# A change to a kernel

A Trainium2 kernel in Tile. Each change is traced through the code before it is run; then its result is given, and at the end why.

## The inputs

From the reference program:

~~~python
D_MODEL = 1024
BATCH = 1
SEQ = 1024
DEPTH = 2
GRID_W = 64
CTX_LEN = 256
HEAD_DIM = 64
D_CONV = 512
CONV_K = 31
NA_HEADS = 8
NA_MAX_ROWS = 8
NA_COLS = 16
WA_HEADS = 8
WA_KV_HEADS = 2
WA_WINDOW = 128
WA_BLOCK = 128
ROPE_BASE = 10000.0
EPS = 1e-6
D_NA = NA_HEADS * HEAD_DIM
D_WA = WA_HEADS * HEAD_DIM
D_WA_KV = WA_KV_HEADS * HEAD_DIM
SPLIT_SIZES = (2 * D_CONV, D_CONV, D_NA, D_NA, D_NA, D_NA, D_WA, D_WA_KV, D_WA_KV, D_WA, 3 * D_MODEL)
D_IN = sum(SPLIT_SIZES)
SPLIT_POINTS = tuple(int(v) for v in np.cumsum(SPLIT_SIZES)[:-1])
SPLIT_STARTS = (0,) + SPLIT_POINTS
kernel_name = 'hybrid_conv_natten_swa_prefix_dit_block'
_drawn_inputs = setup_inputs
def setup_inputs(seed: int = 0) -> dict:
    key = jax.random.key(seed)
    ks = jax.random.split(key, 24)
    L = DEPTH
    def nrm(k, shape, s):
        return jax.random.normal(k, shape, jnp.float32) * s
    return {
        'x': nrm(ks[0], (BATCH, SEQ, D_MODEL), 1.0),
        'c': nrm(ks[1], (BATCH, D_MODEL), 1.0),
        'ctx': nrm(ks[2], (BATCH, CTX_LEN, D_MODEL), 1.0),
        'c_ctx': nrm(ks[3], (D_MODEL,), 1.0),
        'norm_g': 1.0 + nrm(ks[4], (L, D_MODEL), 0.02),
        'w_ada': nrm(ks[5], (L, D_MODEL, 3 * D_MODEL), 0.5 * D_MODEL ** -0.5),
        'b_ada': nrm(ks[6], (L, 3 * D_MODEL), 0.02),
        'w_in': nrm(ks[7], (L, D_MODEL, D_IN), D_MODEL ** -0.5),
        'conv_w': nrm(ks[8], (L, CONV_K, D_CONV), CONV_K ** -0.5),
        'conv_b': nrm(ks[9], (L, D_CONV), 0.02),
        'cln_g': 1.0 + nrm(ks[10], (L, D_CONV), 0.02),
        'cln_b': nrm(ks[11], (L, D_CONV), 0.02),
        'w_proj_a': nrm(ks[12], (L, D_CONV, D_MODEL), D_CONV ** -0.5),
        'na_q_norm': 1.0 + nrm(ks[13], (L, HEAD_DIM), 0.02),
        'na_k_norm': 1.0 + nrm(ks[14], (L, HEAD_DIM), 0.02),
        'na_rpb': nrm(ks[15], (L, NA_HEADS, 2 * NA_MAX_ROWS - 1, 2 * NA_COLS - 1), 0.1),
        'w_proj_b': nrm(ks[16], (L, D_NA, D_MODEL), D_NA ** -0.5),
        'wa_q_norm': 1.0 + nrm(ks[17], (L, HEAD_DIM), 0.02),
        'wa_k_norm': 1.0 + nrm(ks[18], (L, HEAD_DIM), 0.02),
        'wa_sink': nrm(ks[19], (L, WA_HEADS), 1.0),
        'w_proj_c': nrm(ks[20], (L, D_WA, D_MODEL), D_WA ** -0.5),
        'w_o': nrm(ks[21], (L, D_MODEL, D_MODEL), D_MODEL ** -0.5),
    }
def setup_inputs(seed=0):
    import zlib
    import numpy as np
    out = dict(_drawn_inputs(seed))
    spreads = {}
    factors = {'ctx': 4.247,
     'norm_g': 8.0,
     'b_ada': 5.991,
     'conv_b': 8.0,
     'cln_g': 8.0,
     'cln_b': 8.0,
     'na_q_norm': 8.0,
     'na_k_norm': 8.0,
     'na_rpb': 8.0,
     'wa_q_norm': 8.0,
     'wa_k_norm': 8.0,
     'wa_sink': 8.0}
    for name, (base, spread) in spreads.items():
        noise = np.random.default_rng([zlib.crc32(name.encode()), seed]).standard_normal(out[name].shape)
        drawn = base * np.exp(spread * noise) if base else spread * noise
        out[name] = jnp.asarray(drawn.astype(out[name].dtype))
    for name, factor in factors.items():
        out[name] = (out[name] * factor).astype(out[name].dtype)
    return out
~~~

## The kernel

This version passes the check below. Parts that the changes do not touch are left out, as marked.

~~~python
from contextlib import ExitStack
import numpy as np
import concourse.bass as bass
import concourse.tile as tile
from concourse import mybir
from concourse._compat import with_exitstack
F32 = mybir.dt.float32
F32R = mybir.dt.float32r
I32 = mybir.dt.int32
AF = mybir.ActivationFunctionType
ALU = mybir.AluOpType
AX = mybir.AxisListType
PSUM = bass.MemoryType.PSUM
DRAM = bass.MemoryType.DRAM
L = 2
D = 1024
S = 1024
NC = 256
T = S + NC
EPS = 1e-6
# ... lines 21 to 27 stand in the diff
ORDER = ("u1", "u2", "u3", "u4", "g0", "u5", "g1", "g2", "g3")
WF = 4
RF = 2
# ... lines 31 to 37 stand in the diff
KC = 8
UW = 384
UC = 320
TAPS = 31
CPAD = 15
VP = 8
GROUPS = ((0, 512), (512, 512), (1024, 256))
@with_exitstack
def hybrid_block_kernel(
    ctx: ExitStack,
    tc: tile.TileContext,
    xT, cc, w_ada, b_ada, norm_g, wU, wG, wF, wP, wO,
    conv_w, conv_b, cln_g, cln_b,
    na_gain, wa_gain, na_bias, wa_sink, wa_mask, rope, ident_in,
    out,
    dbg=None,
    stop=None,
):
# ... lines 56 to 58 left out
    const = ctx.enter_context(tc.tile_pool(name="const", bufs=1))
    hpool = ctx.enter_context(tc.tile_pool(name="hpool", bufs=1))
    ps_mm = ctx.enter_context(tc.tile_pool(name="ps_mm", bufs=2, space=PSUM))
    ps_s = ctx.enter_context(tc.tile_pool(name="ps_s", bufs=1, space=PSUM))
    ps_t = ctx.enter_context(tc.tile_pool(name="ps_t", bufs=1, space=PSUM))
    ps_pv = ctx.enter_context(tc.tile_pool(name="ps_pv", bufs=1, space=PSUM))
    ps_tr = ctx.enter_context(tc.tile_pool(name="ps_tr", bufs=1, space=PSUM))
    dram = ctx.enter_context(tc.tile_pool(name="dram", bufs=1, space=DRAM))
    c_t = const.tile([128, KC, 2], F32, name="c_t")
    nc.sync.dma_start(out=c_t, in_=cc)
    ident = const.tile([128, 128], F32, name="ident")
    nc.sync.dma_start(out=ident, in_=ident_in)
    ones = const.tile([128, 128], F32, name="ones")
    nc.vector.memset(ones, 1.0)
    sc_t = const.tile([128, KC, 2], F32, name="sc_t")
    nc.scalar.activation(sc_t, c_t, AF.Tanh, scale=0.5)
    nc.vector.tensor_scalar(sc_t, sc_t, 0.5, 0.5, ALU.mult, ALU.add)
    nc.vector.tensor_tensor(sc_t, sc_t, c_t, ALU.mult)
    small = ctx.enter_context(tc.tile_pool(name="small", bufs=1))
    sp = ctx.enter_context(tc.tile_pool(name="sp", bufs=1))
    x1_d = dram.tile([KC, 128, T], F32, name="x1_d")
    glu_d = dram.tile([4, 128, T], F32, name="glu_d")
    cv_d = dram.tile([4, 128, T], F32, name="cv_d")
    mg_d = {br: dram.tile([KC, 128, T], F32, name=f"mg_{br}_d") for br in "abc"}
    act_d = {br: dram.tile([4, 128, T], F32, name=f"act_{br}_d") for br in "abc"}
    v_d = [[dram.tile([T, 256 if u < 4 else 128], F32, name=f"v_d{l}{u}") for u in range(6)] for l in range(L)]
    qk_d = [[dram.tile([T, 256 if u < 4 else UC], F32, name=f"qk_d{l}{u}") for u in range(6)] for l in range(L)]
    def dump(name, ap):
        if dbg is not None and name in dbg:
            nc.sync.dma_start(out=dbg[name], in_=ap)
    def rsqrt(pool, v, y, tag, bufs):
        shape = list(v.shape)
        a = pool.tile(shape, F32, tag=tag, bufs=bufs, name="rs_a")
        nc.vector.tensor_scalar(a.bitcast(I32), v.bitcast(I32), 1, None, ALU.logical_shift_right)
        nc.vector.tensor_scalar(y.bitcast(I32), a.bitcast(I32), -1, 0x5F3759DF - (1 << 31), ALU.mult, ALU.add)
        for _ in range(3):
            nc.vector.scalar_tensor_tensor(a, y, 0.5, v, ALU.mult, ALU.mult)
            nc.vector.tensor_tensor(a, a, y, ALU.mult)
            nc.vector.scalar_tensor_tensor(y, a, 1.5, y, ALU.subtract, ALU.mult)
    mods = []
    for l in range(L):
        m = const.tile([128, 24, 2], F32, name=f"mod{l}")
        mods.append(m)
    def load_layer_consts(l):
        t = {}
        def ld(nm, src, shape):
            t[nm] = const.tile(shape, F32, tag="lc_" + nm, bufs=2, name=f"lc_{nm}{l}")
            nc.sync.dma_start(out=t[nm], in_=src)
        ld("b_ada", b_ada[l], [128, 24])
        ld("norm_g", norm_g[l], [128, KC])
        yield t
        ld("conv_w", conv_w[l], [128, 4, TAPS])
        ld("conv_b", conv_b[l], [128, 4])
        ld("cln_g", cln_g[l], [128, 4])
        ld("cln_b", cln_b[l], [128, 4])
        ld("na_gain", na_gain[l], [128, 2])
        ld("sink", wa_sink[l], [128, 8])
        nc.vector.tensor_scalar(t["conv_b"], t["conv_b"], 2.0, None, ALU.mult)
        nc.vector.tensor_scalar(t["cln_g"], t["cln_g"], 0.25, None, ALU.mult)
        nc.vector.tensor_scalar(t["cln_b"], t["cln_b"], 0.5, None, ALU.mult)
        nc.vector.tensor_scalar(t["sink"], t["sink"], -1.0, None, ALU.mult)
        t["kg"] = const.tile([128, 1], F32, tag="lc_kg", bufs=2, name=f"kg{l}")
        nc.vector.scalar_tensor_tensor(
            t["kg"], t["na_gain"][:, 0:1], 0.125, t["na_gain"][:, 1:2], ALU.mult, ALU.mult
        )
    def ada_wide(l, lc, pool):
        src = w_ada[l].rearrange("(k p) n -> p k n", p=128)
        g = const.tile([128, KC, 2], F32, tag="gcol", name=f"gcol{l}")
        def turn(j0, row):
            pt = ps_tr.tile([128, 512], F32, tag="tr", name="ada_pt")
            for j in range(2):
                nc.tensor.transpose(pt[:, 2 * j:2 * j + 2], row[:, j * 128:(j + 1) * 128], ident[0:2, 0:2])
            nc.vector.tensor_tensor(
                mods[l][:, j0:j0 + 2, :], pt[:, 0:4].rearrange("p (j c) -> p j c", c=2),
                lc["b_ada"][:, j0:j0 + 2, None].to_broadcast([128, 2, 2]), ALU.add,
            )
            if j0 >= 8:
                gain_cols(l, lc, g, j0 - 8, 2)
        last = None
        for q in range(4):
            for j0 in (2 * q, 8 + 2 * q):
                ps = mm_tile("ada_ps")
                for k0 in range(0, KC, 4):
                    w = pool.tile([128, 4, 256], F32, tag="ada", bufs=6, name="w_ada_t")
                    nc.sync.dma_start(out=w, in_=src[:, k0:k0 + 4, j0 * 128:j0 * 128 + 256])
                    for k in range(4):
                        nc.tensor.matmul(
                            ps[0:2, 0:256], lhsT=sc_t[:, k0 + k, :], rhs=w[:, k, :],
                            start=(k0 + k == 0), stop=(k0 + k == KC - 1)
                        )
                row = pool.tile([2, 256], F32, tag="ada_r", bufs=2, name="ada_row")
                nc.vector.tensor_copy(row, ps[0:2, 0:256])
                if last is not None:
                    turn(*last)
# ... lines 153 to 190 stand in the diff
            lc["norm_g"][:, k0:k0 + nk, None].to_broadcast([128, nk, 2]), ALU.add, ALU.mult
        )
    def split_tiles(gi):
        n = GROUPS[gi][1]
        hh = hpool.tile([128, KC, n], F32R, tag=f"hh{gi}", name=f"hh{gi}")
        hl = hpool.tile([128, KC, n], F32R, tag=f"hl{gi}", name=f"hl{gi}")
        return hh, hl
# ... lines 198 to 204 stand in the diff
                return
            sq = self.pool.tile([128, 512], F32, tag="t", bufs=3, name="sq")
            nc.scalar.activation(sq[:, 0:self.n], x, AF.Square)
            nc.vector.tensor_tensor(self.acc, self.acc, sq[:, 0:self.n], ALU.add)
        def steps(self, l, xt, g):
            n, gi, pool = self.n, self.gi, self.pool
            nb = n // 128
            ps = ps_tr.tile([128, 512], F32, tag="tr", name="ss_ps")
            for j in range(nb):
                nc.tensor.matmul(
                    ps[:, j:j + 1], lhsT=self.acc[:, j * 128:(j + 1) * 128], rhs=ones[:, 0:1], start=True, stop=True
                )
            v = small.tile([128, 4], F32, tag="nv", bufs=2, name="n_var")[:, 0:nb]
            r = small.tile([128, 4], F32, tag="nr", bufs=2, name="n_rstd")[:, 0:nb]
            nc.vector.tensor_scalar(v, ps[:, 0:nb], 1.0 / D, EPS, ALU.mult, ALU.add)
            rsqrt(small, v, r, "na", 2)
            dg = pool.tile([128, 512], F32, tag="t", bufs=3, name="diag")
            for j in range(nb):
                nc.gpsimd.tensor_scalar(dg[:, j * 128:(j + 1) * 128], ident, r[:, j:j + 1], 1.0, ALU.mult, ALU.mult)
            yield
            ps = ps_tr.tile([128, 512], F32, tag="tr", name="sr_ps")
            nc.tensor.matmul(ps[:, 0:n], lhsT=ones, rhs=dg[:, 0:n], start=True, stop=True)
            nc.scalar.activation(self.acc, ps[:, 0:n], AF.Copy)
# ... lines 228 to 231 left out
            for k in range(KC):
                nc.vector.tensor_tensor(xt[:, k, :], xt[:, k, :], self.acc, ALU.mult)
                nc.gpsimd.tensor_scalar(
                    xt[:, k, :], xt[:, k, :], g[:, k, ci:ci + 1], mods[l][:, k, ci:ci + 1], ALU.mult, ALU.add
# ... lines 236 to 239 left out
    def unit_weights(src, pa):
        n = src.shape[2]
        ws = []
        for k in range(KC):
            raw = pa.tile([128, UW], F32, tag="ru", bufs=RU, name="ru")
            nc.sync.dma_start(out=raw[:, 0:n], in_=src[:, k, :])
# ... lines 246 to 248 left out
            ws.append(w)
        return ws
    def wa_rope(v, t, pool, tab):
# ... lines 252 to 258 left out
        for e in range(2):
            cs, sn = tab[:, 8 if e else t, 0, :], tab[:, 8 if e else t, 1, :]
            nc.gpsimd.tensor_tensor(a1, vv[:, :, e], cs[:, None, None, :].to_broadcast(bc), ALU.mult)
            nc.gpsimd.tensor_tensor(a2, vv[:, :, e], sn[:, None, None, :].to_broadcast(bc), ALU.mult)
            nc.gpsimd.tensor_tensor(vv[:, :, e, 0], a1[:, :, 0], a2[:, :, 1], ALU.subtract)
            nc.gpsimd.tensor_tensor(vv[:, :, e, 1], a1[:, :, 1], a2[:, :, 0], ALU.add)
    def project_unit(l, u, h, pa, st, ws=None):
        na = u < 4
        nh = 4 if na else 5
        nqk = 64 * nh
        if ws is None:
# ... lines 270 to 275 left out
        late = []
        def send():
            while late:
                dst, src = late.pop(0)
                nc.sync.dma_start(out=dst, in_=src)
        for t in range(10):
# ... lines 282 to 285 left out
            c0 = 0 if full else (128 if na else 256)
# ... lines 287 to 313 left out
            nv = 2 if na else 1
            pv = ps[:, nqk:UW].rearrange("p (a d) -> p a d", d=64)
# ... lines 316 to 327 left out
        ps = ps_tr.tile([128, 512], F32, tag="tr", name="t_ps")
# ... lines 329 to 342 left out
    def build_head(l, st, u, pb, half, na, kload=None, qload=None, scale=None):
        rstd = st[u]
        nqt = 10 if l == 0 else 8
        src = qk_d[l][u].rearrange("(t p) c -> p t c", p=128)
        parts = []
        if kload:
# ... lines 349 to 359 left out
            def turn_k(gi):
# ... lines 361 to 363 left out
                ps, hi, lo = ordered(na, gi, ps[:, 0:n], kh, kl)
# ... lines 365 to 381 left out
        def turn_q(gi):
            o, n = GROUPS[gi]
            ps, hi, lo = ordered(na, gi, transposed(nmq, gi, na)[64 * half:64 * half + 64, 0:n], qt[0:64], qt[64:128])
# ... lines 385 to 388 left out
        for n, (norm, _, gi) in enumerate(parts):
# ... lines 390 to 436 left out
    def wa_tiles(l, head, st, lc, pb, hs, mask_t):
        kk, qt = hs["kk"], hs["qt"]
        src = v_d[l][4 + head // 4].rearrange("(t p) c -> p t c", p=128)
# ... lines 440 to 443 left out
        wv = st["wv"]
        dst = act_d["c"][head // 2][64 * (head % 2):64 * (head % 2) + 64]
        sink = lc["sink"][:, head:head + 1]
        for n2 in range(5 if l == 0 else 4):
            pair = [None, dst[:, n2 * 256:(n2 + 1) * 256].rearrange("p (g x) -> p g x", g=2), False]
            for i in range(2):
                n = 2 * n2 + i
                if n < 8:
                    b0, b1 = max(n - 1, 0), min(n + 2, 8)
                    w = (b1 - b0) * 128
                    for b in range(b0, b1):
                        if b not in wv:
                            wv[b] = pb.tile([128, 128], F32R, tag="vp", bufs=VP, name="wv")
# ... lines 457 to 467 left out
    class Tile:
# ... lines 469 to 473 left out
        def scores(self):
            w, pb, k0 = self.w, self.pb, self.b0 * 128
# ... lines 476 to 508 left out
        def turn(self):
# ... lines 510 to 513 left out
            self.pt = self.pb.tile([128, 5, 2, 128], F32R, tag="pt", bufs=2, name="pt")
# ... lines 515 to 517 left out
        def values(self):
            if self.idx == 0:
                self.pair[0] = new_pv()
            pv = self.pair[0][:, self.idx].rearrange("p b c -> p (b c)")
            for c in range(self.nch):
                nc.tensor.matmul(
                    pv, lhsT=self.vlist[c], rhs=self.pt[:, c].rearrange("p i q -> p (i q)"),
# ... lines 525 to 528 left out
    def combine(pv, dst, na, pb):
# ... lines 530 to 537 left out
        if na:
            o = o.rearrange("p g (i x) -> p i g x", i=2)
            b, e = [v.rearrange("p i (g x) -> p i g x", g=2) for v in (b, e)]
        nc.gpsimd.tensor_tensor(o, b, e, ALU.add)
        flush()
        unsent.append((dst, ob[0:64]))
    unsent = []
    def flush():
        while unsent:
            dst, src = unsent.pop()
            nc.sync.dma_start(out=dst, in_=src)
    def new_pv():
        t = ps_pv.tile([128, 512], F32, tag="pv", name="pv")
        return t.rearrange("p (a b c) -> p a b c", a=2, b=2)
    def load_w(src, pw, eng=nc.gpsimd):
        n = src.shape[1]
        raw = pw.tile([128, 4, 128], F32, tag="rf", bufs=RF, name="rf")
        nc.sync.dma_start(out=raw[:, 0:n, :], in_=src)
        w = pw.tile([128, 2, 4, 128], F32R, tag="wf", bufs=WF, name="wf")
# ... lines 557 to 559 left out
    def load_block(src, pw, eng=(nc.gpsimd, nc.gpsimd)):
        return chunks_of([load_w(src[:, 4 * i:4 * i + 4, :], pw, eng[i]) for i in range(2)])
    def run(gen):
        for _ in gen:
            pass
    class Fill:
        def __init__(self):
            self.items = []
            self.debt = 0.0
            self.done = set()
        def add(self, name, gen):
            self.items.append((name, gen))
        def pull(self, ns):
            self.debt += ns
            while self.debt > 0 and self.items:
                self.step()
            if not self.items:
                self.debt = 0.0
        def step(self):
            try:
                self.debt -= next(self.items[0][1])
            except StopIteration:
                self.done.add(self.items.pop(0)[0])
        def finish(self, name):
            while any(n == name for n, _ in self.items):
                self.step()
            self.debt = 0.0
# ... lines 587 to 598 left out
    def mm_tile(name):
        return ps_mm.tile([128, 512], F32, tag="mm", name=name)
    flip = [0]
    def s_tile(name):
        flip[0] ^= 1
        if flip[0]:
            return ps_s.tile([128, 1024], F32, tag="s", name=name)
        return ps_t.tile([128, 1024], F32, tag="t", name=name)
    def glu(l, c, h, pa, ngr):
        ws = unit_weights(wG[l, c], pa)
        yield SWITCH_NS
        for gi in range(ngr):
            o, n = GROUPS[gi]
            pg = mm_tile("glu_g")
            yield from product(lambda k, b: ws[k][:, b, 0:128], KC, h[gi], n, pg)
            yield 3 * max(n / 2.4, 107)
            pvv = mm_tile("glu_v")
            yield from product(lambda k, b: ws[k][:, b, 128:256], KC, h[gi], n, pvv)
            for i in range(0, n, 256):
                t = pa.tile([128, UC], F32, tag="stg", bufs=2, name="glu_t")[:, 0:256]
                nc.scalar.activation(t, pg[:, i:i + 256], AF.Tanh, scale=0.5)
# ... lines 620 to 639 stand in the diff
        odd = None
        for k in range(1, TAPS):
            tap = lc["conv_w"][:, c, k:k + 1]
# ... lines 643 to 698 stand in the diff
        yield from product(w, KC, h[gi], n, ps)
        nc.scalar.activation(t, ps[:, 0:n], AF.Tanh, scale=0.5)
        nc.vector.scalar_tensor_tensor(t, t, 1.0, ps[:, 0:n], ALU.add, ALU.mult)
        yield 3 * max(n / 2.4, 107)
    def gated(br, c, gi, t, ov, og):
        o, n = GROUPS[gi]
        a0, a1 = t, ov[:, 0:n]
        if br == "b" and gi < 2:
            a0 = a0.rearrange("p (r b c) -> p r b c", r=8, b=8)
            a1 = a1.rearrange("p (b r c) -> p r b c", b=8, r=8)
        nc.gpsimd.tensor_tensor(a0, a0, a1, ALU.mult)
        nc.scalar.activation(og[gi][0][:, c, :], t, AF.Copy)
        nc.gpsimd.tensor_tensor(og[gi][1][:, c, :], t, f32(og[gi][0][:, c, :]), ALU.subtract)
    def gated_tiles(po, ngr):
        og = []
        for gi in range(ngr):
            n = GROUPS[gi][1]
            og.append((
                po.tile([128, 4, n], F32R, tag=f"ogh{gi}", name=f"ogh{gi}"),
                po.tile([128, 4, n], F32R, tag=f"ogl{gi}", name=f"ogl{gi}"),
            ))
        return og
    I0 = {"a": 0, "b": 4, "c": 8}
    J0 = {"a": 12, "b": 20, "c": 28}
    class Pace:
        def __init__(self, gen, share):
            self.gen, self.share, self.credit = gen, share, 0.0
        def pull(self, ns):
            self.credit += ns * self.share
            while self.credit > 0:
                cost = next(self.gen, None)
                if cost is None:
                    self.credit = -1e12
                else:
                    self.credit -= cost
        def finish(self):
            run(self.gen)
    def along(gen, side):
# ... lines 737 to 749 stand in the diff
            for gi in range(ngr):
                o, n = GROUPS[gi]
                flip ^= 1
                ps = s_tile("mg_ps") if merges.wide and flip else mm_tile("mg_ps")
                yield from product(w, KC, h[gi], n, ps)
# ... lines 755 to 769 stand in the diff
            if c < 3:
                ws.append(load_block(wF[l, I0[br] + c + 1], pw))
            for gi in range(ngr):
                o, n = GROUPS[gi]
                ov = px.tile([128, 544], F32, tag="cv", bufs=1, name="ov")
                nc.sync.dma_start(out=ov[:, 0:n], in_=act_d[br][c][:, o:o + n])
# ... lines 776 to 782 stand in the diff
                wps.append(chunks_of([load_w(wP[l, pi, f + 2], pw)]))
            for gi in range(ngr):
# ... lines 785 to 791 stand in the diff
                    nc.vector.scalar_tensor_tensor(y[gi][:, f, :], t[:, 0:n], 1.0, pp[:, 0:n], ALU.add, ALU.mult)
                else:
                    nc.vector.scalar_tensor_tensor(t[:, 0:n], t[:, 0:n], 1.0, pp[:, 0:n], ALU.add, ALU.mult)
                    nc.gpsimd.tensor_tensor(y[gi][:, f, :], y[gi][:, f, :], t[:, 0:n], ALU.add)
    def output_pass(l, gi, y, ysp, pw, px, xsrc, norm=None, side=iter(()), ns=0):
        o, n = GROUPS[gi]
        ci = 1 if gi == 2 else 0
        for f in range(KC):
            w = load_block(wO[l, f], pw, (nc.gpsimd, nc.gpsimd if gi == 0 else nc.vector))
            xr = px.tile([128, 544], F32, tag="cv", bufs=1, name="xr")
            nc.sync.dma_start(out=xr[:, 0:n], in_=xsrc[f][:, o:o + n])
            ps = mm_tile("wo_ps")
            run(product(w, KC, ysp, n, ps))
            nc.vector.scalar_tensor_tensor(
                y[:, f, :], ps[:, 0:n], mods[l][:, 16 + f, ci:ci + 1], xr[:, 0:n], ALU.mult, ALU.add
            )
            dst = out if l == L - 1 else x1_d
            nc.sync.dma_start(out=dst[f][:, o:o + n], in_=y[:, f, :])
            if norm:
                norm.add(y[:, f, :], f)
            for _ in range(ns if f > 1 else 1):
                next(side, None)
    def sched():
        return tc.manual_schedule(engines={mybir.EngineType.PE})
    def attention(l, st, lc, pb, fill):
        need = {0: 0, 2: 1, 4: 2, 6: 3, 8: 4, 12: 5}
        info = [{} for _ in range(16)]
# ... lines 819 to 823 left out
        def build(i):
            if i in need:
                fill.finish(f"u{need[i]}")
            if i < 8:
                return na_build(l, i, st, lc, pb, info[i])
            return wa_build(l, i - 8, st, lc, pb, info[i])
        first = build(0)
        next(first)
        fill.pull(FIRST_NS)
        for _ in first:
            fill.pull(1500.0)
        last = []
        for i in range(16):
            nxt = None
            tiles = na_tiles(l, i, lc, pb, info[i], bias_t, mask_t) if i < 8 else wa_tiles(l, i - 8, st, lc, pb, info[i], mask_t)
            for n, tile_ in enumerate(tiles):
                tile_.scores()
                f = FILL_NS[l] * (0.6 if tile_.w == 0 else 1.0)
                fill.pull(f * 0.5)
                if len(last) > TL - 1:
                    last[-TL].turn()
# ... lines 845 to 847 left out
                if nxt is not None and (n == LOAD_AT or n > BUILD_AT[l][i % 2]):
                    next(nxt, None)
                fill.pull(f * 0.5)
# ... lines 851 to 853 left out
            if nxt is not None:
                run(nxt)
        for i in range(TL, 0, -1):
            last[-i].turn()
# ... lines 858 to 860 left out
    def advance(gen, tiles):
        for _ in range(KC * tiles):
            next(gen)
    ctx.enter_context(sched())
# ... lines 865 to 871 left out
    def side_pool(l, nm, left):
        return tc.tile_pool(name=f"{nm}{l}", bufs=1, reuse_waits="tile", side="left" if left == (l == 0) else "right")
    lcg = load_layer_consts(0)
    lc = next(lcg)
    spa = ExitStack()
    pa = spa.enter_context(side_pool(0, "pa", True))
    with side_pool(0, "st", False) as st:
        xs = {gi: st.tile([128, KC, GROUPS[gi][1]], F32, name=f"x{gi}") for gi in range(3)}
        def load_x(gi, parts):
            o, n = GROUPS[gi]
            for k in range(0, KC, KC // parts):
                e = k + KC // parts
                nc.sync.dma_start(out=xs[gi][:, k:e, :], in_=xT[k:e, :, o:o + n].rearrange("k p t -> p k t"))
        norms = {gi: Norm(gi, st) for gi in (0, 1)}
        for i, g in enumerate(ada_wide(0, lc, st)):
            if i == 0:
                load_x(0, 4)
            if i == 2:
                for k in range(KC):
                    norms[0].add(xs[0][:, k, :], k)
            if i == 3:
                step0 = norms[0].steps(0, xs[0], g)
            if i in (4, 5):
                next(step0)
# ... lines 896 to 899 left out
        run(lcg)
        run(step0)
        unit0 = project_unit(0, 0, h, pa, state, ws0)
        for gi in (1, 2):
            if gi == 2:
                norms[2] = Norm(2, st)
            for k in range(KC):
                norms[gi].add(xs[gi][:, k, :], k)
            step = norms[gi].steps(0, xs[gi], g)
            advance(unit0, 2)
            next(step)
            advance(unit0, 1)
            run(step)
        run(unit0)
    for l in range(L):
        ngr = 3 if l == 0 else 2
        pools = {}
        sw = ExitStack()
        fill = Fill()
        merges = Merges()
        def end_fill():
# ... lines 921 to 967 stand in the diff
        def split_y(gi):
            ysp[gi] = split_tiles(gi)
            for k in range(KC):
                nc.scalar.activation(ysp[gi][0][:, k, :], y[gi][:, k, :], AF.Copy, scale=0.25)
                nc.vector.scalar_tensor_tensor(
                    ysp[gi][1][:, k, :], y[gi][:, k, :], 0.25, f32(ysp[gi][0][:, k, :]), ALU.mult, ALU.subtract
                )
                yield
        run(split_y(0))
        xsrc = xT if l == 0 else x1_d
        if l + 1 == L:
            run(split_y(1))
            for gi in range(2):
                output_pass(l, gi, y[gi], ysp[gi], pw, px, xsrc)
            sw.close()
            return
        spa = ExitStack()
        pa = spa.enter_context(side_pool(l + 1, "pa", True))
        lc = lc_next
        g = const.tile([128, KC, 2], F32, tag="gcol", name=f"gcol{l + 1}")
        gain_cols(l + 1, lc, g, 0, KC)
        def splits():
            yield from split_y(1)
            yield from split_y(2)
        rest = splits()
        norms = {0: Norm(0, px), 1: Norm(1, px)}
        output_pass(l, 0, y[0], ysp[0], pw, px, xsrc, norms[0], rest, 2)
        run(rest)
        h = {}
        ws0 = unit_weights(wU[l + 1, 0], pa)
        step = norms[0].steps(l + 1, y[0], g)
        output_pass(l, 1, y[1], ysp[1], pw, px, xsrc, norms[1], step, 2)
        run(step)
        norms[2] = Norm(2, px)
        step = norms[1].steps(l + 1, y[1], g)
        output_pass(l, 2, y[2], ysp[2], pw, px, xsrc, norms[2], step, 2)
        run(step)
        unit0 = project_unit(l + 1, 0, h, pa, state, ws0)
        step = norms[2].steps(l + 1, y[2], g)
        advance(unit0, 1)
        next(step)
        advance(unit0, 1)
        run(step)
        run(unit0)
        sw.close()
_ORDER = [
    "xT", "cc", "w_ada", "b_ada", "norm_g", "wU", "wG", "wF", "wP", "wO", "conv_w", "conv_b", "cln_g", "cln_b",
    "na_gain", "wa_gain", "na_bias", "wa_sink", "wa_mask", "rope", "ident_in",
]
def _layout(inp):
    f = np.float32
    a = {k: np.asarray(v) for k, v in inp.items()}
    r = {}
    xt = np.concatenate([a["x"][0], a["ctx"][0]], axis=0).T
    r["xT"] = xt.reshape(KC, 128, T)
    r["cc"] = np.stack([a["c"][0].reshape(KC, 128).T, a["c_ctx"].reshape(KC, 128).T], axis=-1)
    r["w_ada"] = a["w_ada"]
    cols = lambda v, n: v.reshape(L, n, 128).transpose(0, 2, 1)
    r["b_ada"] = cols(a["b_ada"], 24)
    r["norm_g"] = cols(a["norm_g"], KC)
    w = a["w_in"]
    us = []
    for u in range(4):
        us.append(np.concatenate([w[:, :, b + u * 128:b + (u + 1) * 128] for b in (1536, 2048, 2560)], axis=-1))
    for g in range(2):
        us.append(np.concatenate([
            w[:, :, 3584 + g * 256:3584 + (g + 1) * 256], w[:, :, 4096 + g * 64:4096 + (g + 1) * 64],
            w[:, :, 4224 + g * 64:4224 + (g + 1) * 64]], axis=-1))
    r["wU"] = np.stack(us, axis=1).reshape(L, 6, KC, 128, UW).transpose(0, 1, 3, 2, 4)
    r["wG"] = np.stack([
        np.concatenate([w[:, :, 512 + c * 128:640 + c * 128], w[:, :, c * 128:128 + c * 128]], axis=-1)
        for c in range(4)], axis=1).reshape(L, 4, KC, 128, 256).transpose(0, 1, 3, 2, 4)
    starts = [1024, 3072, 4352] + [4864 + 512 * i for i in range(6)]
    blocks = np.concatenate([w[:, :, s:s + 512] for s in starts], axis=-1)
    r["wF"] = blocks.reshape(L, KC, 128, 36, 128).transpose(0, 3, 2, 1, 4)
    r["wP"] = np.stack([a["w_proj_a"], a["w_proj_b"], a["w_proj_c"]], axis=1).reshape(
        L, 3, 4, 128, KC, 128).transpose(0, 1, 4, 3, 2, 5)
    r["wO"] = a["w_o"].reshape(L, KC, 128, KC, 128).transpose(0, 3, 2, 1, 4)
    r["conv_w"] = a["conv_w"].reshape(L, TAPS, 4, 128).transpose(0, 3, 2, 1)
    for n in ("conv_b", "cln_g", "cln_b"):
        r[n] = cols(a[n], 4)
    r["na_gain"] = np.stack([np.concatenate([a[n]] * 2, axis=-1) for n in ("na_q_norm", "na_k_norm")], axis=-1)
    r["wa_gain"] = np.broadcast_to(
        np.stack([a["wa_q_norm"]] * 4 + [a["wa_k_norm"]], axis=1)[:, None], (L, 128, 5, 64))
# ... lines 1052 to 1076 left out
def kernel(**inputs):
# ... lines 1078 to 1081 left out
    args = [
        nc.dram_tensor("in_" + n, arrays[n].shape, mybir.dt.from_np(arrays[n].dtype), kind="ExternalInput").ap()
        for n in _ORDER
    ]
    args.append(nc.dram_tensor("out_y", (KC, 128, S), F32, kind="ExternalOutput").ap())
# ... lines 1087 to 1091 left out
~~~

## The check

Each version is built for the chip and then run in the instruction-level simulator with its race detector on. The run must end, and the outputs must be finite and agree with the reference within bounds. A version can fail by a data race, a semaphore race, a deadlock, NaN or inf, wrong values, a read of memory that it has not written, or a refusal by the build. The simulator fills memory that was never written with NaN and refuses most reads of bytes that still belong to an earlier tile. Tile gives a tile its slot at its first write; tiles of one tag take their slots in the order in which the code first writes them, while other ready work may be reordered; a deadlock over slots is found when the kernel is built.

## Change 1, to the kernel above

~~~diff
--- before.py
+++ after.py
@@ -21,7 +21,7 @@
 NEG = -3.0e38
 FILL_NS = (1975.0, 2300.0)
 FIRST_NS = 8000.0
-SHARE = (1.0, 0.7)
+SHARE = (0.9, 0.6)
 LOAD_AT = 0
 SWITCH_NS = 0.0
 BUILD_AT = ((0, 1), (0, 1))
@@ -31,7 +31,6 @@
 WU = 8
 RU = 5
 CVA = 2
-EARLY = 3
 END_NS = 4000.0
 TL = 2
 SOLO = 4
@@ -153,38 +152,46 @@
                 last = (j0, row)
                 yield g
         turn(*last)
-    def ada_block(l, lc, j0, px):
-        src = w_ada[l].rearrange("(k p) n -> p k n", p=128)
-        ncol = 1 if l == L - 1 and j0 >= 16 else 2
-        acc = px.tile([128, 544], F32, tag="cva", bufs=CVA, name="ada_acc")
-        av = acc[:, 0:512].rearrange("p (c n) -> p c n", c=2)
-        for k0 in range(0, KC, 2):
-            if k0 % 4:
-                w = px.tile([128, 544], F32, tag="ln_s", name="w_ada_s")
-            else:
-                w = px.tile([128, 544], F32, tag="cvr", name="w_ada_s")
-            wv = w[:, 0:512].rearrange("p (k n) -> p k n", k=2)
-            nc.sync.dma_start(out=wv, in_=src[:, k0:k0 + 2, j0 * 128:j0 * 128 + 256])
-            for k in range(k0, k0 + 2):
-                for c in range(ncol):
-                    s = sc_t[:, k, c:c + 1]
-                    if k == 0:
-                        nc.vector.tensor_scalar(av[:, c], wv[:, 0], s, None, ALU.mult)
-                    else:
-                        nc.vector.scalar_tensor_tensor(av[:, c], wv[:, k - k0], s, av[:, c], ALU.mult, ALU.add)
-            yield 2 * ncol * 490.0
-        yield 0.0
-        pt = ps_tr.tile([128, 512], F32, tag="tr", name="ada_sum")
-        for j in range(2):
-            for c in range(ncol):
-                nc.tensor.matmul(
-                    pt[:, 2 * j + c:2 * j + c + 1], lhsT=av[:, c, j * 128:(j + 1) * 128], rhs=ones[:, 0:1],
-                    start=True, stop=True
+    def ada_blocks(items, pool):
+        late = []
+        def sums():
+            while late:
+                l, lc, j0, ncol, av = late.pop(0)
+                pt = ps_tr.tile([128, 512], F32, tag="tr", name="ada_sum")
+                for j in range(2):
+                    for c in range(ncol):
+                        nc.tensor.matmul(
+                            pt[:, 2 * j + c:2 * j + c + 1], lhsT=av[:, c, j * 128:(j + 1) * 128], rhs=ones[:, 0:1],
+                            start=True, stop=True
+                        )
+                nc.vector.tensor_tensor(
+                    mods[l][:, j0:j0 + 2, 0:ncol], pt[:, 0:4].rearrange("p (j c) -> p j c", c=2)[:, :, 0:ncol],
+                    lc["b_ada"][:, j0:j0 + 2, None].to_broadcast([128, 2, ncol]), ALU.add,
                 )
-        nc.vector.tensor_tensor(
-            mods[l][:, j0:j0 + 2, 0:ncol], pt[:, 0:4].rearrange("p (j c) -> p j c", c=2)[:, :, 0:ncol],
-            lc["b_ada"][:, j0:j0 + 2, None].to_broadcast([128, 2, ncol]), ALU.add,
-        )
+        for l, lc, j0 in items:
+            src = w_ada[l].rearrange("(k p) n -> p k n", p=128)
+            ncol = 1 if l == L - 1 and j0 >= 16 else 2
+            acc = pool.tile([128, 512], F32, tag="acc0", bufs=2, name="ada_acc")
+            av = acc.rearrange("p (c n) -> p c n", c=2)
+            for k0 in range(0, KC, 2):
+                w = pool.tile([128, 512], F32, tag="acc1", bufs=2, name="w_ada_s")
+                wv = w.rearrange("p (k n) -> p k n", k=2)
+                nc.sync.dma_start(out=wv, in_=src[:, k0:k0 + 2, j0 * 128:j0 * 128 + 256])
+                for k in range(k0, k0 + 2):
+                    for c in range(ncol):
+                        s = sc_t[:, k, c:c + 1]
+                        if k == 0:
+                            nc.vector.tensor_scalar(av[:, c], wv[:, 0], s, None, ALU.mult)
+                        else:
+                            nc.vector.scalar_tensor_tensor(
+                                av[:, c], wv[:, k - k0], s, av[:, c], ALU.mult, ALU.add
+                            )
+                yield 2 * ncol * 490.0
+                if k0 == 4:
+                    sums()
+            late.append((l, lc, j0, ncol, av))
+        yield 6000.0
+        sums()
     def gain_cols(l, lc, g, k0, nk):
         nc.vector.scalar_tensor_tensor(
             g[:, k0:k0 + nk], mods[l][:, 8 + k0:8 + k0 + nk, :], 1.0,
@@ -198,7 +205,7 @@
     class Norm:
         def __init__(self, gi, pool):
             self.gi, self.pool, self.n = gi, pool, GROUPS[gi][1]
-            self.acc = pool.tile([128, 544], F32, tag=("cva", "cvr")[gi % 2], bufs=(CVA, 1)[gi % 2], name="sqa")[:, 0:self.n]
+            self.acc = pool.tile([128, 512], F32, tag=("acc0", "acc1")[gi % 2], bufs=2, name="sqa")[:, 0:self.n]
         def add(self, x, k):
             if k == 0:
                 nc.scalar.activation(self.acc, x, AF.Square)
@@ -620,20 +627,15 @@
                 nc.vector.scalar_tensor_tensor(t, t, 1.0, pvv[:, i:i + 256], ALU.add, ALU.mult)
                 nc.sync.dma_start(out=glu_d[c][:, o + i:o + i + 256], in_=t)
             yield 3 * max(n / 2.4, 107)
-    def conv(l, gi, c, lc, px, turn):
-        o, n = GROUPS[gi]
-        lo, hi = (0, S) if gi < 2 else (S, T)
-        a = px.tile([128, 544], F32, tag="cva", bufs=CVA, name="cv_in")
-        s0, s1 = max(o - CPAD, lo), min(o + n + CPAD, hi)
-        d0 = s0 - (o - CPAD)
-        if d0:
-            nc.vector.memset(a[:, 0:d0], 0.0)
-        if d0 + s1 - s0 < n + 2 * CPAD:
-            nc.vector.memset(a[:, d0 + s1 - s0:n + 2 * CPAD], 0.0)
-        nc.sync.dma_start(out=a[:, d0:d0 + s1 - s0], in_=glu_d[c][:, s0:s1])
+    def conv(l, lo, hi, c, lc, pc):
+        n = hi - lo
+        cost = n / 0.96 + 220
+        a = pc.tile([128, S + 2 * CPAD], F32, tag="cva", bufs=CVA, name="cv_in")
+        nc.vector.memset(a[:, 0:CPAD], 0.0)
+        nc.vector.memset(a[:, CPAD + n:2 * CPAD + n], 0.0)
+        nc.sync.dma_start(out=a[:, CPAD:CPAD + n], in_=glu_d[c][:, lo:hi])
         yield 0.0
-        tags = ("cvr", "ln_s") if turn else ("ln_s", "cvr")
-        r = px.tile([128, 544], F32, tag=tags[0], bufs=1, name="cv_out")[:, 0:n]
+        r = pc.tile([128, S], F32, tag="cvr", bufs=2, name="cv_out")[:, 0:n]
         nc.vector.tensor_scalar(
             r, a[:, 0:n], lc["conv_w"][:, c, 0:1], lc["conv_b"][:, c:c + 1], ALU.mult, ALU.add
         )
@@ -643,56 +645,72 @@
             if k < SOLO or k % 2 != SOLO % 2:
                 nc.vector.scalar_tensor_tensor(r, a[:, k:k + n], tap, r, ALU.mult, ALU.add)
             elif odd is None:
-                odd = px.tile([128, 544], F32, tag=tags[1], bufs=1, name="cv_odd")[:, 0:n]
+                odd = pc.tile([128, S], F32, tag="cvo", bufs=1, name="cv_odd")[:, 0:n]
                 nc.vector.tensor_scalar(odd, a[:, k:k + n], tap, None, ALU.mult)
             else:
                 nc.vector.scalar_tensor_tensor(odd, a[:, k:k + n], tap, odd, ALU.mult, ALU.add)
-            if k == TAPS - 1 and odd is not None:
-                nc.vector.tensor_tensor(r, r, odd, ALU.add)
-            yield n / 0.96 + 220
-        nc.sync.dma_start(out=cv_d[c][:, o:o + n], in_=r)
-    def conv_norm(l, gi, lc, pw, px):
+            yield cost
+        nc.vector.tensor_tensor(r, r, odd, ALU.add)
+        nc.sync.dma_start(out=cv_d[c][:, lo:hi], in_=r)
+        yield 2 * cost
+    def conv_norm(l, gi, lc, pc):
         o, n = GROUPS[gi]
+        nb = n // 128
+        step = n / 0.96 + 160
         xs = []
         for c in range(4):
-            pool, tg, nb, sz = ((pw, "t", 3, 512), (px, "cva", CVA, 544), (px, "cva", CVA, 544), (px, "cvr", 1, 544))[c]
-            a = pool.tile([128, sz], F32, tag=tg, bufs=nb, name="ln_in")
+            a = pc.tile([128, 512], F32, tag=f"ln_x{gi}{c}", bufs=1, name="ln_in")
             nc.sync.dma_start(out=a[:, 0:n], in_=cv_d[c][:, o:o + n])
             xs.append(a[:, 0:n])
-        step = n / 0.96 + 160
+        acc = pc.tile([128, 512], F32, tag=f"ln_s{gi}", bufs=1, name="ln_s")[:, 0:n]
         yield 0.0
-        acc = px.tile([128, 544], F32, tag="ln_s", bufs=1, name="ln_s")[:, 0:n]
         nc.vector.tensor_tensor(acc, xs[0], xs[1], ALU.add)
         for c in (2, 3):
             nc.vector.tensor_tensor(acc, acc, xs[c], ALU.add)
         yield 3 * step
         ps = ps_tr.tile([128, 512], F32, tag="tr", name="ln_ps")
         nc.tensor.matmul(ps[:, 0:n], lhsT=ones, rhs=acc, start=True, stop=True)
-        acc = px.tile([128, 544], F32, tag="ln_s", bufs=1, name="ln_q")[:, 0:n]
         for c in range(4):
             nc.vector.scalar_tensor_tensor(xs[c], ps[:, 0:n], -1.0 / 512, xs[c], ALU.mult, ALU.add)
             sq = acc if c == 0 else ps_pv.tile([128, 512], F32, tag="pv", name="ln_sq")[:, 0:n]
             nc.scalar.activation(sq, xs[c], AF.Square)
             if c > 0:
                 nc.vector.tensor_tensor(acc, acc, sq, ALU.add)
-            yield 2 * step
-        v = ps_pv.tile([128, 512], F32, tag="pv", name="ln_ps2")[:, 0:n]
-        nc.tensor.matmul(v, lhsT=ones, rhs=acc, start=True, stop=True)
-        nc.vector.tensor_scalar(v, v, 0.25 / 512, EPS, ALU.mult, ALU.add)
-        rsqrt(ps_tr, v, acc, "tr", 1)
-        yield 12 * step
+        yield 7 * step
+        ps = ps_tr.tile([128, 512], F32, tag="tr", name="ln_ps2")
+        for j in range(nb):
+            nc.tensor.matmul(
+                ps[:, j:j + 1], lhsT=acc[:, j * 128:(j + 1) * 128], rhs=ones[:, 0:1], start=True, stop=True
+            )
+        v = small.tile([128, 4], F32, tag="nv", bufs=2, name="n_var")[:, 0:nb]
+        r = small.tile([128, 4], F32, tag="nr", bufs=2, name="n_rstd")[:, 0:nb]
+        nc.vector.tensor_scalar(v, ps[:, 0:nb], 0.25 / 512, EPS, ALU.mult, ALU.add)
+        rsqrt(small, v, r, "na", 2)
+        for j in range(nb):
+            nc.gpsimd.tensor_scalar(acc[:, j * 128:(j + 1) * 128], ident, r[:, j:j + 1], 1.0, ALU.mult, ALU.mult)
+        yield 2500.0
+        ps = ps_tr.tile([128, 512], F32, tag="tr", name="ln_pr")[:, 0:n]
+        nc.tensor.matmul(ps, lhsT=ones, rhs=acc, start=True, stop=True)
         for c in range(4):
-            nc.vector.tensor_tensor(xs[c], xs[c], acc, ALU.mult)
+            nc.vector.tensor_tensor(xs[c], xs[c], ps, ALU.mult)
             nc.scalar.activation(
                 xs[c], xs[c], AF.Identity, scale=lc["cln_g"][:, c:c + 1], bias=lc["cln_b"][:, c:c + 1]
             )
-            yield step
-        t = px.tile([128, 544], F32, tag="ln_s", bufs=1, name="ln_t")[:, 0:n]
+        yield 4 * step
         for c in range(4):
-            nc.scalar.activation(t, xs[c], AF.Tanh)
-            nc.vector.scalar_tensor_tensor(xs[c], t, 1.0, xs[c], ALU.add, ALU.mult)
+            nc.scalar.activation(acc, xs[c], AF.Tanh)
+            nc.vector.scalar_tensor_tensor(xs[c], acc, 1.0, xs[c], ALU.add, ALU.mult)
             nc.sync.dma_start(out=act_d["a"][c][:, o:o + n], in_=xs[c])
-            yield step
+        yield 4 * step
+    def in_turns(gens):
+        gens = list(gens)
+        while gens:
+            for g in list(gens):
+                cost = next(g, None)
+                if cost is None:
+                    gens.remove(g)
+                else:
+                    yield cost
     def gate(w, h, gi, t):
         n = GROUPS[gi][1]
         ps = mm_tile("gt_ps")
@@ -737,13 +755,6 @@
         for ns in gen:
             side.pull(ns)
     def merge_gates(l, h, pw, ngr, merges):
-        def load():
-            if merges.todo:
-                br, f = merges.todo.pop(0)
-                merges.ready.append((br, f, load_block(wF[l, J0[br] + f], pw)))
-        while len(merges.ready) < 2:
-            load()
-        yield END_NS
         flip = 0
         while merges.ready:
             br, f, w = merges.ready.pop(0)
@@ -755,15 +766,17 @@
                 t = pw.tile([128, 512], F32, tag="t", bufs=3, name="mg_t")
                 nc.scalar.activation(t[:, 0:n], ps[:, 0:n], AF.Tanh, scale=0.5)
                 nc.scalar.dma_start(out=mg_d[br][f][:, o:o + n], in_=t[:, 0:n])
-                merges.done += gi == ngr - 1
                 yield 3 * max(n / 2.4, 107)
-            load()
+            merges.load(l, pw)
     class Merges:
         def __init__(self):
             self.todo = [(br, f) for br in "bca" for f in range(KC)]
-            self.ready, self.wide, self.done = [], False, 0
-    def branch(l, br, h, pw, px, og, y, first, ngr, side):
-        pi = "abc".index(br)
+            self.ready, self.wide = [], False
+        def load(self, l, pw):
+            if self.todo:
+                br, f = self.todo.pop(0)
+                self.ready.append((br, f, load_block(wF[l, J0[br] + f], pw)))
+    def gate_blocks(l, br, h, pw, px, og, ngr, side):
         ws = [load_block(wF[l, I0[br]], pw)]
         for c in range(4):
             w = ws.pop(0)
@@ -776,7 +789,10 @@
                 t = pw.tile([128, 512], F32, tag="t", bufs=3, name="gt_t")[:, 0:n]
                 along(gate(w, h, gi, t), side)
                 gated(br, c, gi, t, ov, og)
+    def project(l, br, pw, og, y, first, ngr, side):
+        pi = "abc".index(br)
         wps = [chunks_of([load_w(wP[l, pi, f], pw)]) for f in range(2)]
+        flip = 0
         for f in range(KC):
             wp = wps.pop(0)
             if f + 2 < KC:
@@ -785,7 +801,8 @@
                 o, n = GROUPS[gi]
                 t = pw.tile([128, 512], F32, tag="t", bufs=3, name="mg_in")
                 nc.sync.dma_start(out=t[:, 0:n], in_=mg_d[br][f][:, o:o + n])
-                pp = s_tile("pp_ps")
+                flip ^= 1
+                pp = s_tile("pp_ps") if flip else mm_tile("pp_ps")
                 along(product(wp, 4, og[gi], n, pp), side)
                 side.pull(3 * max(n / 2.4, 107))
                 if first:
@@ -921,47 +938,50 @@
             spa.close()
             pools["pw"] = sw.enter_context(side_pool(l, "pw", True))
             pools["mg"] = merge_gates(l, h, pools["pw"], ngr, merges)
-            while merges.done < EARLY:
-                yield next(pools["mg"])
+            merges.load(l, pools["pw"])
+            merges.load(l, pools["pw"])
+            yield END_NS
         for nm in ORDER:
             i = int(nm[1])
             fill.add(nm, project_unit(l, i, h, pa, state) if nm[0] == "u" else glu(l, i, h, pa, ngr))
         fill.add("end", end_fill())
+        fill.add("mg", (ns for _ in range(1) for ns in pools["mg"]))
         def side_norm():
-            for i in range(4 * ngr):
-                yield from conv(l, i % ngr, i // ngr, lc, px, i % 2)
-            for gi in range(ngr):
-                yield from conv_norm(l, gi, lc, pw, px)
-        def side_ada():
-            yield from norming
-            for j in range(16, 24, 2):
-                yield from ada_block(l, lc, j, px)
-            if l + 1 < L:
-                for j in range(0, 16, 2):
-                    yield from ada_block(l + 1, lc_next, j, px)
+            for c in range(4):
+                yield from conv(l, 0, S, c, lc, pools["pc"])
+                if ngr == 3:
+                    yield from conv(l, S, T, c, lc, pools["pc"])
+            yield from in_turns(conv_norm(l, gi, lc, pools["pc"]) for gi in range(ngr))
         with side_pool(l, "pb", False) as pb:
             wa_tables(l, pb)
             attention(l, state, lc, pb, fill)
             fill.finish("end")
         pw = pools["pw"]
         merges.wide = True
-        px = sw.enter_context(side_pool(l, "px", True))
-        norming = side_norm()
-        if l + 1 < L:
-            lcg = load_layer_consts(l + 1)
-            lc_next = next(lcg)
-            run(lcg)
-        side = Pace(side_ada(), SHARE[0])
-        along(pools["mg"], side)
-        side.share = SHARE[1]
         spo = ExitStack()
         po = spo.enter_context(side_pool(l, "po", False))
+        with side_pool(l, "pc", True) as pools["pc"]:
+            norming = Pace(side_norm(), SHARE[0])
+            along(pools["mg"], norming)
+            if l + 1 < L:
+                lcg = load_layer_consts(l + 1)
+                lc_next = next(lcg)
+                run(lcg)
+            og = gated_tiles(po, ngr)
+            gate_blocks(l, "b", h, pw, pools["pc"], og, ngr, norming)
+            norming.finish()
+        px = sw.enter_context(side_pool(l, "px", True))
         py = sw.enter_context(side_pool(l, "py", True))
         y = {gi: py.tile([128, KC, GROUPS[gi][1]], F32, name=f"y{gi}") for gi in range(ngr)}
+        cols = [(l, lc, j) for j in range(16, 24, 2)]
+        if l + 1 < L:
+            cols += [(l + 1, lc_next, j) for j in range(0, 16, 2)]
+        side = Pace(ada_blocks(cols, px), SHARE[1])
         for br in "bca":
-            if br == "a":
-                run(norming)
-            branch(l, br, h, pw, px, gated_tiles(po, ngr), y, br == "b", ngr, side)
+            if br != "b":
+                og = gated_tiles(po, ngr)
+                gate_blocks(l, br, h, pw, px, og, ngr, side)
+            project(l, br, pw, og, y, br == "b", ngr, side)
         side.finish()
         spo.close()
         ysp = {}
~~~

### Trace

1. Hunks in order.
- `SHARE` becomes (0.9, 0.6) and `EARLY` goes: pacing only.
- `ada_block` becomes `ada_blocks`: tags `acc0`, `acc1` (bufs 2, [128,512]), sums deferred, PSUM tag `tr`.
- `Norm.acc` moves to `acc0`/`acc1`.
- `conv` spans a whole sequence in pool `pc`: `cva` [128,1054]×2, `cvr` [128,1024]×2, `cvo` [128,1024]×1.
- `conv_norm`: tags `ln_x{gi}{c}`, `ln_s{gi}`; rstd through `small` tags `nv`, `nr`, `na`, a diagonal in `acc`, three `tr` tiles, `pv`.
- `in_turns` interleaves the `conv_norm` generators.
- `merge_gates` loses its preload; `Merges.load` is added.
- `branch` splits into `gate_blocks` and `project`; `pp` alternates `s_tile` and `mm_tile`.
- Main loop: `end_fill` preloads two blocks, fill item "mg" is added, `pc` opens beside `po` and `pw`, `px`/`py` open after `pc` closes.

2. Does `pc` fit? Bytes per partition in layer 0 (ngr=3):
- `cva` 2×4216 = 8432, plus padding.
- `cvr` 8192, `cvo` 4096.
- `ln_x` 12×2048 = 24576, `ln_s` 3×2048 = 6144.
- `cv` (from `gate_blocks`) 2176.
The total is about 53.6 KB. `po` holds 2×4×1280×4 = 40960. `hpool` holds 2×8×1280×4 = 81920. `pw` holds `rf` 4096, `wf` 4×4096 = 16384 and `t` 6144, so 26624. These four sum to 53616+40960+81920+26624 = 203120. Printed `const` tiles: `ident` 512, `ones` 512, `conv_w` 2×496, the rest under 1.5 KB, about 3.5 KB. Running total: about 206.6 KB.

3. Compare with the passing code's peak: `po` 40960, `py` 8×1280×4 = 40960, old `px` (`cva` 2×2176, `cvr`, `ln_s`, `cv` 2176 each) 10880. That is 92800 beside `pw` and `hpool`. The new phase has `po`+`pc` = 94576, so 1776 bytes more, slightly higher with padding of `cva`. The later phase has new `px` = 4096+4096+2176 = 10368, smaller than before. The Trainium skill, "SBUF — State Buffer", gives about 208 KiB usable, 212992 bytes. That leaves about 6.3 KB for `small`, `sp` and padding. The contents of `sp` are in lines left out. The printed tiles fit; the margin is thin.

4. Fill item "mg". The generator expression's outermost iterable is `range(1)`, so `pools["mg"]` is looked up only at the first `next`, after `end_fill` set it. `finish("end")` steps only while "end" is in the list. If attention drains into "mg", it runs with `merges.wide` False and uses `mm_tile` only, so attention's `s`/`t` banks are untouched. `along(pools["mg"], norming)` resumes the same generator object. `ready` starts with 2 blocks, 4 `wf` slots, WF=4. `merges.load` follows the last group of a popped block, whose matmuls are already issued, as with the old `load()`. All 24 blocks are drained by the loop.

5. `conv`, n=1024. Memsets cover 0:15 and 1039:1054, the DMA covers 15:1039. Tap k=30 reads 30:1054, inside the tile. For n=256: 0:15, 15:271, 271:286; the last read ends at 286. `glu_d[c]` is written by g0..g3, all ahead of "end". With SOLO=4, taps 1–3 and odd k go to `r`; k=4 creates `odd`, and even k up to 30 add to it, so `odd` exists at the final add. The `cv_d` store is issued before the last yield. `cvo` has one slot, and its last reader precedes the next conv's first write. Order suffices here.

6. `conv_norm` in turns with one `tr` slot and one `pv` slot. Can a PSUM tile be live over a yield?
- Round 2: adds into `acc`.
- Round 3: `ln_ps` is written and read by four `scalar_tensor_tensor` before `yield 7 * step`. Each `ln_sq` is written by ScalarE and read by VectorE at once.
- Round 4: `ln_ps2` is read into `v` before `yield 2500.0`.
- Round 5: `ln_pr` has its four reads before `yield 4 * step`.
None crosses a yield. `v`, `r` and `rs_a` also live within round 4, so two slots serve three groups. The `ln_x`/`ln_s` tags are per group, so no slot is shared across generators.

7. Values. `acc` is read by the mean matmul and then overwritten by `Square` at c=0; it is one tile, so the dependency is tracked. `matmul(ps[:, j:j+1], lhsT=acc[:, j*128:...], rhs=ones[:, 0:1])` gives token j·128+p's sum of squares on partition p. Each is a complete group with start and stop, so cleared written-bits lose no data. `0.25 / 512` and EPS are unchanged. `rsqrt` runs three sign-flipping steps from a negative seed and ends positive. `ident * r[:, j]` forms a diagonal, and `ones.T @ acc` broadcasts rstd per token column. For gi=2, nb=2 covers n=256 fully.

8. Operand legality. The GpSimd `tensor_scalar` touches `acc`, `ident` and `r`, all SBUF. `tensor_tensor(xs[c], xs[c], ps)` has one PSUM input, which the Trainium skill, "PSUM — Partial Sum Buffer", allows. The largest matmul output is 512 fp32 columns. `rsqrt` now works in SBUF only.

9. PE is manually scheduled. Can a side matmul stall in a cycle? `ln_ps` waits on VectorE adds, DMAs from `cv_d` and the previous `tr` readers, all issued earlier in program order. A side pull happens inside a `product`, whose PSUM tile is `mm`, `s` or `t`, never `tr` or `pv`. The old sharing of `pw` tag `t` by `ln_in` is removed, which drops a slot wait. In `gate_blocks` `ov` has one slot, read by `gated` before the next load. No wait points forward.

10. `ada_blocks`. Item 0 (j0=16) writes `acc0` slot 0; `sums()` at k0=4 finds `late` empty. Item 1 takes slot 1 and, after k0=4, sums item 0. Item 2's first write needs slot 0, released by matmuls already issued. The last item (layer 0: l+1, j0=14; layer 1: j0=22, ncol=1) is summed after `yield 6000.0`, which `side.finish()` reaches. With ncol=1 only columns 0 and 2 of `pt` are written and read. `mods[l][:, 16+f]` and `gain_cols(l+1)` are read after `side.finish()`.

11. `Norm` tags. In `st`, norms 0 and 1 take `acc0` and `acc1`, norm 2 takes the second `acc0` slot; shape and bufs agree with `ada_blocks` in `px`. `st` shrinks neither much nor grows much: 8192 against 6528 bytes. At that time `pa`, `st` (40960 + 24576 of `ada` + small tags) and `hpool` are live; `pa` is partly left out, so that total cannot be formed.

12. `project`. `pp` from `mm_tile` is read by the following `scalar_tensor_tensor` before two more `mm` tiles are taken. `og` for "b" lives in `po`, which outlives `pc`. `act_d["a"]` is stored before `norming.finish()` returns, ahead of `gate_blocks` for "a". In layer 0 the order on the left side is `pw`, `pc` (closed), `px`, `py`; `px` reuses `pc`'s bytes under `reuse_waits="tile"`. `lcg` is rebound inside the `with`, and `lc_*` has two slots for two layers.

13. Weighing. No fault follows from the printed lines. The open risk is SBUF space: about 1.8 KB over the old peak in step 3 and 1.7 KB more in `st`, with some tiles left out, which would show as a build refusal. The riskiest new access is the single `tr` slot under `in_turns`, closed because `nc.vector.tensor_tensor(xs[c], xs[c], ps, ALU.mult)` and the other readers all precede their yields. The forecast is a pass.

Verdict before the run: it passes the check (chance of passing: 66 in 100).

### Result

The version passed the check. It also gave the right result on a Trainium2 chip.

## Why change 1 passed

A near version was refused by the build:

~~~text
ValueError: Not enough space for pool "py0" with 40 kb per partition, max_allocated=0 in MemoryType.SB. There was 34.4375 kb per partition left
  Pool allocated at kernel.py:974
  line 1108, in kernel: hybrid_block_kernel(tc, *args)
~~~

From that version to this one:

~~~diff
--- before.py
+++ after.py
@@ -172,8 +172,8 @@
             src = w_ada[l].rearrange("(k p) n -> p k n", p=128)
             ncol = 1 if l == L - 1 and j0 >= 16 else 2
-            acc = pool.tile([128, 512], F32, tag="ada", bufs=2, name="ada_acc")
+            acc = pool.tile([128, 512], F32, tag="acc0", bufs=2, name="ada_acc")
             av = acc.rearrange("p (c n) -> p c n", c=2)
             for k0 in range(0, KC, 2):
-                w = pool.tile([128, 512], F32, tag="w_ada", bufs=2, name="w_ada_s")
+                w = pool.tile([128, 512], F32, tag="acc1", bufs=2, name="w_ada_s")
                 wv = w.rearrange("p (k n) -> p k n", k=2)
                 nc.sync.dma_start(out=wv, in_=src[:, k0:k0 + 2, j0 * 128:j0 * 128 + 256])
@@ -206,5 +206,5 @@
         def __init__(self, gi, pool):
             self.gi, self.pool, self.n = gi, pool, GROUPS[gi][1]
-            self.acc = pool.tile([128, 544], F32, tag=("cva", "cvr")[gi % 2], bufs=(CVA, 1)[gi % 2], name="sqa")[:, 0:self.n]
+            self.acc = pool.tile([128, 512], F32, tag=("acc0", "acc1")[gi % 2], bufs=2, name="sqa")[:, 0:self.n]
         def add(self, x, k):
             if k == 0:
~~~

The place that the message names is SBUF space where `py` (8×1280×4 = 40960 bytes, 40 KiB) opens after `px`, with `po` and `pw` still open. The rule is the builder's: tiles of one tag in a pool share its `bufs` slots, and each further tag adds its own. The message shows that a pool which does not fit is refused.

`px` serves both `ada_blocks(cols, px)` and `Norm(0, px)`, `Norm(1, px)`, `Norm(2, px)`. In the near version `ada_blocks` used `ada` and `w_ada` (4096 bytes each), while `Norm` kept `cva` (2×2176) and `cvr` (2176). The message reports 34.4375 kb left for the 40 kb of `py0`, 5.5625 short.

Here `tag=("acc0", "acc1")[gi % 2], bufs=2` puts `Norm.acc` in the same slots as `ada_acc` (`acc0`) and `w_ada_s` (`acc1`). That removes 4352+2176 = 6528 bytes, 6.375 KiB, so 40.8125 KiB is left and `py` fits by 832 bytes (computed, not printed). The kernel before the change avoided the overflow the same way: `ada_block`, `conv` and `Norm` shared `cva` and `cvr`.

The sharing is safe because `side.finish()` issues the last `sums()` before any `Norm.add` first writes those tags in `px`.

The trace in hindsight. The space risk was placed in the wrong phase: the tight point is `py`, 832 bytes spare, not `pc`. Step 3's "smaller than before" for `px` decided it and holds, by 512 bytes.

Step 3 omits tag `t` (3×2048), which `Norm` takes from `px`. "New `px` = … 10368" is 16512 from printed lines; "10880" is 17024; "92800" is 98944. "1776 bytes more" is false: `po`+`pc` = 94576 is 4368 below the old peak. Step 13's "1.8 KB over the old peak" repeats this.

Steps 3 and 11 rested on left-out tiles of `sp` and `pa`; the build's acceptance settles both.

To carry over. When a change renames pool tags or moves helpers between pools, list every tag of each pool from every function that receives it, classes called later included, and compare each pool's bytes with the passing version at every point where a further pool opens.
